# A change to a kernel

A Trainium2 kernel in raw Bass. Each change is traced through the code before it is run; then its result is given, and at the end why.

## The inputs

From the reference program:

~~~python
D_MODEL = 1024
BATCH = 1
SEQ = 256
DEPTH = 2
DEC_BATCH = 8
DEC_SEQ = 8
PAST_LEN = 2048
PAGE_SIZE = 128
A_HEADS = 8
A_HEAD_DIM = 64
A_WIDTH = A_HEADS * A_HEAD_DIM
DECAY_LORA = 64
AAA_LORA = 64
GATE_LORA = 128
A_PROJ = 3 * A_WIDTH + DECAY_LORA + AAA_LORA + GATE_LORA
B_BLOCKS = 8
B_WIDTH = 512
B_BLOCK = B_WIDTH // B_BLOCKS
CONV_W = 4
LRU_C = 8.0
C_HEADS = 4
C_KDIM = 128
C_VDIM = 128
C_KWIDTH = C_HEADS * C_KDIM
C_WIDTH = C_HEADS * C_VDIM
CHUNK = 64
N_IN = A_PROJ + 2 * B_WIDTH + 2 * C_KWIDTH + 2 * C_WIDTH + 3 * D_MODEL
D_FF = 2816
RMS_EPS = 1e-6
GN_EPS = 64e-5
kernel_name = 'hybrid_rwkv7_rglru_hgrn2_decode_step'
~~~

The reference program's inputs, by name, type and shape:

~~~text
x_prompt: float32 [1, 256, 1024]
x_sample: float32 [8, 8, 1024]
state_rwkv: float32 [2, 8, 8, 64, 64]
state_shift: float32 [2, 8, 1792]
state_lru: float32 [2, 8, 512]
state_conv: float32 [2, 8, 3, 512]
state_hgrn: float32 [2, 8, 4, 128, 128]
ffn1_pre_g: float32 [2, 1024]
ffn1_post_g: float32 [2, 1024]
ffn1_wg: float32 [2, 1024, 2816]
ffn1_wu: float32 [2, 1024, 2816]
ffn1_wd: float32 [2, 2816, 1024]
mix_pre_g: float32 [2, 1024]
mix_post_g: float32 [2, 1024]
w_in: float32 [2, 1024, 7936]
rwkv_mu: float32 [2, 1792]
rwkv_w0: float32 [2, 512]
rwkv_w2: float32 [2, 64, 512]
rwkv_a0: float32 [2, 512]
rwkv_a2: float32 [2, 64, 512]
rwkv_g2: float32 [2, 128, 512]
rwkv_k_k: float32 [2, 512]
rwkv_k_a: float32 [2, 512]
rwkv_r_k: float32 [2, 8, 64]
rwkv_ln_g: float32 [2, 512]
rwkv_ln_b: float32 [2, 512]
lru_conv_w: float32 [2, 4, 512]
lru_conv_b: float32 [2, 512]
lru_wa: float32 [2, 8, 64, 64]
lru_ba: float32 [2, 512]
lru_wx: float32 [2, 8, 64, 64]
lru_bx: float32 [2, 512]
lru_lam: float32 [2, 512]
hgrn_lb_logits: float32 [2, 512]
hgrn_norm_g: float32 [2, 512]
proj_a: float32 [2, 512, 1024]
proj_b: float32 [2, 512, 1024]
proj_c: float32 [2, 512, 1024]
w_out: float32 [2, 1024, 1024]
ffn2_pre_g: float32 [2, 1024]
ffn2_post_g: float32 [2, 1024]
ffn2_wg: float32 [2, 1024, 2816]
ffn2_wu: float32 [2, 1024, 2816]
ffn2_wd: float32 [2, 2816, 1024]
~~~

## The kernel

This version passes the check below. Parts that the changes do not touch are left out, as marked.

~~~python
from contextlib import ExitStack
import numpy as np
import concourse.bass as bass
from concourse import mybir
F32 = mybir.dt.float32
F32R = mybir.dt.float32r
U32 = mybir.dt.uint32
ALU = mybir.AluOpType
ACT = mybir.ActivationFunctionType
AX = mybir.AxisListType
P = 128
D = 1024
KD = D // P
L = 2
TP = 256
NB = 8
TS = 8
T = TP + NB * TS
DFF = 2816
KF = DFF // P
CH = 64
NCH = T // CH
HP = 4
BLK = 2048
EPS = 1e-6
GN_EPS = 64e-5
EM05 = float(np.exp(-0.5))
B_F1, B_A, B_B, B_C, B_G0, B_G1, B_PROJ, B_OUT, B_F2, NBLK = 0, 34, 42, 46, 54, 58, 66, 72, 76, 110
NFF = 2 * (B_A - B_F1)
Q_F1, Q_A, Q_B, Q_C, Q_G0, Q_G1, Q_PROJ, Q_OUT, Q_F2, NPAIR = 0, 26, 34, 38, 46, 50, 58, 70, 74, 100
A_ORDER = (0, 2, 4, 1, 3, 5)
def mixer_order():
    low_rank = [B_A + 6, B_A + 7]
    a = [B_A + i for i in A_ORDER]
    turns = [b for p in range(HP) for b in (B_C + 2 * p, B_C + 2 * p + 1, B_B + p)]
    return low_rank + a + turns
H_A, H_PROJ, H_OUT, NHALF = 2, 14, 26, 34
def half_block(h):
    if h < H_A:
        return B_A + h, 0
    h0, b = (H_A, B_A + 2) if h < H_PROJ else (H_PROJ, B_PROJ)
    return b + (h - h0) // 2, (h - h0) % 2
def last_half(j):
    if j < B_A + 2:
        return j - B_A
    return H_A + 2 * (j - B_A - 2) + 1 if j < B_B else H_PROJ + 2 * (j - B_PROJ) + 1
def half_homes():
    first = [("P0", "P3"), ("P1", "P4"), ("P2", "P5"), ("WA0", "WA1")]
    last = [("WB0", "LO"), ("WB1", "SS"), ("WA0", "U0"), ("WA1", "U1")]
    homes = [("WA0", "WA1")]
    homes += [first[(h - 1) % 4] for h in range(1, H_PROJ)]
    homes += [last[(h - H_PROJ) % 4] for h in range(H_PROJ, NHALF)]
    return homes
HOMES = half_homes()
PARAMS = [("ffn1_pre_g", 8), ("ffn1_post_g", 8), ("mix_pre_g", 8), ("mix_post_g", 8), ("ffn2_pre_g", 8),
# ... lines 56 to 58 left out
PCOL = {}
# ... lines 60 to 63 left out
NPARAM = _n
# ... lines 65 to 90 left out
CONST_AT = constants()[1]
NCONST = sum(w for _, w in CONST_AT.values())
def trunk(nc, xT, wstream, smallw, params, logits, consts, st_shift, st_rwkv, st_lru, st_conv, st_hgrn,
          yT, o_shift, o_rwkv, o_lru, o_conv, o_hgrn):
    ctx = ExitStack()
    with ctx:
        def sb(name, *shape):
            return ctx.enter_context(nc.sbuf_tensor(name, [P, *shape], F32))
        def shared(name, *shape, views=(), whole=()):
            with ExitStack() as before:
                split = [before.enter_context(nc.sbuf_tensor(n, [P, *s], F32R)) for n, s in views]
            for n, s in whole:
                with ExitStack() as before:
                    split.append(before.enter_context(nc.sbuf_tensor(n, [P, *s], F32R)))
            return sb(name, *shape), *split
        def sem(name):
            return ctx.enter_context(nc.semaphore(name))
        cst = sb("cst", NCONST)
        def const(name, *shape):
            a, w = CONST_AT[name]
            v = cst[:, a:a + w]
            return v.rearrange("p (a b) -> p a b", a=shape[0]) if shape else v
        ident, ones, blk, istack = const("ident"), const("ones"), const("blk"), const("istack")
# ... lines 114 to 127 left out
        lgt = sb("lgt", 4, 4)
        lbc = sb("lbc", 2, 4)
        E = sb("E", 5, NCH, P)
        YE = sb("YE", NCH, P)
# ... lines 132 to 166 left out
        def chunks(v):
            return v.rearrange("p (c s) -> p c s", c=NCH)
# ... lines 169 to 174 left out
        def streams(v):
            return v.rearrange("p (b v) -> p b v", b=NB)
# ... lines 177 to 190 left out
        XPW = 3 + TP + NB * (3 + TS)
# ... lines 192 to 203 left out
        def full_half(h):
            j, c = half_block(h)
            if h < H_A:
                return raw[j % 2][:, 0:KD * P].rearrange("p (k n) -> p k n", k=KD)
            if H_PROJ <= h < H_OUT:
                return raw[j % 2][:, :].rearrange("p (k n) -> p k n", k=4)[:, :, 256 * c:256 * c + 256]
            return raw[j % 2][:, :].rearrange("p (k n) -> p k n", k=KD)[:, :, P * c:P * c + P]
        def split_half(h):
            return [rooms[r].rearrange("p (k n) -> p k n", k=4 if H_PROJ <= h < H_OUT else KD) for r in HOMES[h]]
        dps = ctx.enter_context(nc.psum_tensor("dps", [P, 4, 512], F32))
        mx = ctx.enter_context(nc.psum_tensor("mx", [P, 4, 512], F32))
        mx01 = mx[:, 0:2, :].rearrange("p b n -> p (b n)")
        mx23 = mx[:, 2:4, :].rearrange("p b n -> p (b n)")
        names = """const_loaded lg_loaded x_loaded prm_loaded prm_ready sw_loaded shift_loaded lru_loaded ss_loaded hs_loaded
        block_done full_done half_done half_hi half_lo branch_hi branch_lo merged_hi merged_lo x_new sq_ready hi_ready lo_ready uf_ready uh_ready sum_done rt_ready u_ready h_ready
        lgexp_in lgexp_out zero_ready eps_ready pl_ready pa_ready pbc_ready lora_in_ready lora_act_ready lora_done lora_ready
        kk0_ready kksq_ready kn_done norm_ready rkr_ready rk_done rkv_ready cumm_ready gam_ready ve_ready
        e_ready abq_done abq_ready tok_done tok_ready ao_ready z_done z_ready pt_done t_ready
        p_done pn_ready u_done uc_ready s_done s_ready y_done ye_ready sp_done spn_ready sy_done su_done
        suc_ready sst_done ye4_ready yt_done yt_ready mean_done dev_ready devsq_ready var_done sd_ready oa_ready
        ss_stored ssn_ready shift_stored shift_out_ready
        xc_ready lg_done lgate_ready spln_ready lam_ready a_ready b2_ready bs_ready ob_ready
        lru_out_ready lru_stored
        hsig_ready hq_ready att_done qk_ready ht_done ht_ready hkt_ready hst1_done hst1_ready
        hb_ready hst_done o_done osq_ready om_done osd_ready oc_ready hs_stored hsn_ready
        merged_ready y_stored lru_free ss_free hs_free""".split()
        S = {n: sem(n) for n in names}
        w_loaded = [sem("w_loaded0"), sem("w_loaded1")]
        pair_free = [sem("pair_free0"), sem("pair_free1")]
        def pcol(name, i, n=1):
            a = PCOL[name]
            return prm[:, a + i:a + i + n] if isinstance(i, int) else prm[:, bass.ds(i + a, n)]
        def tiles_at(t, i, n):
            return t[:, i:i + n, :] if isinstance(i, int) else t[:, bass.ds(i, n), :]
        def tile_at(t, i):
            return t[:, i, :] if isinstance(i, int) else t[:, bass.ds(i, 1), :].rearrange("p a t -> p (a t)")
        def wait_block(eng, l, f, j):
            eng.wait_ge(S["block_done"], l * NFF + (j + (B_A * f + 3)))
        def wait_half(eng, l, h):
            eng.wait_ge(S["half_done"], l * NHALF + (h + 1))
        def wait_full(eng, l, j):
            eng.wait_ge(S["full_done"], l * (B_PROJ - B_B) + (j - B_B + 1))
        block = ctx.enter_context(nc.Block())
        @block.sync
        def _(sp):
            sp.dma_start(x[:, :, :], xT).then_inc(S["x_loaded"], 16)
            sp.dma_start(cst[:, :], consts).then_inc(S["const_loaded"], 16)
            def load(l, i, b, s):
                sp.dma_start(raw[s][:, :], wstream[bass.ds(l * NBLK + i * 2 + (b + s), 1), :, :]
                             .rearrange("a p n -> (a p) n")).then_inc(w_loaded[s], 16)
            def raw_free(l, j):
                if j < B_A + 2:
                    sp.wait_ge(S["lo_ready"], l * NFF + (j + 1))
                elif j < B_B + 2 or j >= B_PROJ + 2:
                    sp.wait_ge(S["half_lo"], l * NHALF + (last_half(j - 2) + 1))
                else:
                    wait_full(sp, l, j - 2)
            for l in range(L):
                with sp.Fori(0, B_A // 2) as i:
                    for s in range(2):
                        sp.wait_ge(S["lo_ready"], l * NFF + i * 2 + (s + 1))
                        load(l, i, 0, s)
                order = mixer_order()
                for j in range(B_A, B_G0):
                    s = j % 2
                    raw_free(l, j)
                    load(l, 0, order[j - B_A] - s, s)
                for j in range(B_G0, B_F2 + 2):
                    raw_free(l, j)
                    load(l, 0, j - j % 2, j % 2)
                with sp.Fori(0, B_A // 2 - 1) as i:
                    for s in range(2):
                        sp.wait_ge(S["lo_ready"], l * NFF + i * 2 + (B_A + 2 + s + 1))
                        load(l, i, B_F2 + 2, s)
            sp.wait_ge(S["x_new"], (3 * L + 1) * 4)
            sp.dma_start(yT, x[:, :, :]).then_inc(S["y_stored"], 16)
            sp.wait_ge(S["y_stored"], 16)
        @block.gpsimd
        def _(pool):
            pool.dma_start(prm_all[:, :, :], params.rearrange("l p n -> p l n")).then_inc(S["prm_loaded"], 16)
            pool.dma_start(lg[:, :, :], logits).then_inc(S["lg_loaded"], 16)
            for free in ("lru_free", "ss_free", "hs_free"):
                pool.sem_inc(S[free], 1)
            def lay(t, l):
                return t[bass.ds(l, 1)]
            for l in range(L):
                pool.wait_ge(S["x_new"], l * 12 + 4)
                pool.dma_start(sw[:, :, :], lay(smallw, l).rearrange("a p k n -> (a p) k n"))\
                    .then_inc(S["sw_loaded"], 16)
                pool.dma_start(shift_in[:, :, :], lay(st_shift, l).rearrange("a p k n -> (a p) k n"))\
                    .then_inc(S["shift_loaded"], 16)
                pool.dma_start(lru_in[:, :, :], lay(st_lru, l).rearrange("a p k n -> (a p) k n"))\
                    .then_inc(S["lru_loaded"], 16)
                pool.dma_start(conv_in[:, :, :, :].rearrange("p k b n -> p k (b n)"),
                               lay(st_conv, l).rearrange("a p k n -> (a p) k n")).then_inc(S["lru_loaded"], 16)
                pool.wait_ge(S["pa_ready"], l * 2 + 2)
                nc.gpsimd.tensor_copy(shift_out[:, :, 0:1], pa[:, :, TP - 1:TP])
# ... lines 301 to 326 left out
                for p in range(4):
                    n = l * 4 + p
                    pool.wait_ge(S["oc_ready"], n + 1)
                    pool.dma_start(hs[:, :, :], st_hgrn[bass.ds(n, 1)].rearrange("a p b v -> (a p) b v"))\
                        .then_inc(S["hs_loaded"], 16)
                    pool.wait_ge(S["hsn_ready"], n + 1)
                    pool.dma_start(o_hgrn[bass.ds(n, 1), :, 0:1, :].rearrange("a p b v -> (a p) (b v)"), hst[:, 1, :])\
# ... lines 334 to 339 left out
            pool.wait_ge(S["lru_stored"], 32 * L)
            pool.wait_ge(S["ss_stored"], 32 * HP * L)
            pool.wait_ge(S["hs_stored"], 32 * 4 * L)
        @block.tensor
        def _(pe):
            pe.sem_inc(S["block_done"], 2)
            pe.wait_ge(S["const_loaded"], 16)
            def block_in(l, half, s):
                pe.wait_ge(w_loaded[s], (l * (NBLK // 2) + half) * 16 + 16)
            def pair_wait(l, qhalf, s):
                pe.wait_ge(pair_free[s], l * (NPAIR // 2) + qhalf + 1)
            def product(out, h, k, n0, src, first, last):
                wh, wl = split_half(h)
                hi, lo_ = src
                for i, (w, v) in enumerate(((wh, hi), (wh, lo_), (wl, hi))):
                    m = pe.matmul(out, w[:, k, n0:n0 + P], v[:, k, :], start=first and i == 0,
                                  stop=last and i == 2, skip_group_check=True)
                return m
            def half_tiles(l, h, fresh=False):
                j, c = half_block(h)
                pe.wait_ge(S["half_lo"], l * NHALF + (h + 1))
                if c == 0:
                    pair_wait(l, (Q_A + j - B_A) // 2, j % 2)
                for k in range(KD):
                    if fresh and k % 2 == 0:
                        u_wait(l, 1, k)
                    m = product(dps[:, 2 * (j % 2) + c, 0:T], h, k, 0, (uh, ul), k == 0, k == KD - 1)
                m.then_inc(S["half_done"], 1)
            def two_halves(l, h):
                half_tiles(l, h)
                half_tiles(l, h + 1)
# ... lines 371 to 380 left out
                        m = pe.matmul(dps[:, 2 * s + c, 0:T], w[:, k, c * P:(c + 1) * P], u[:, k, :],
                                      start=k == 0, stop=k == KD - 1, skip_group_check=True)
                        if i % 16 == 15:
                            m.then_inc(S["full_done"], 1)
                    done[0] += n
                return some
            def norm_sum(l, idx, turns=range(4)):
                for j in turns:
                    pe.wait_ge(S["sq_ready"], l * 24 + (4 * idx + j + 1))
                    for k in (2 * j, 2 * j + 1):
                        m = pe.matmul(mx[:, 3, 0:T], ones, sq[:, k, :], start=k == 0, stop=k == KD - 1,
                                      skip_group_check=True)
                    if j == 3:
                        m.then_inc(S["sum_done"], 1)
            def u_wait(l, n, k):
                pe.wait_ge(S["u_ready"], l * 12 + (4 * n + k // 2 + 1))
            def split_tiles(s, kt, hi, lo_, half, first=True, last=True, k0=0, fresh=None):
                wh, wl = (v[s][:, 0:kt * 256].rearrange("p (k n) -> p k n", k=kt) for v in (whi, wlo))
                for c in range(2):
                    for k in range(kt):
                        if fresh and c == 0 and k % 2 == 0:
                            u_wait(*fresh, k)
                        for i, (w, v) in enumerate(((wh, hi), (wh, lo_), (wl, hi))):
                            m = pe.matmul(dps[:, 2 * half + c, 0:T], w[:, k, c * P:(c + 1) * P], v[:, k0 + k, :],
                                          start=first and k == 0 and i == 0, stop=last and k == kt - 1 and i == 2,
                                          skip_group_check=True)
                return m
            def ffn(l, b, q, f):
                def split_in(i, j):
                    pe.wait_ge(S["lo_ready"], l * NFF + i * 2 + (B_A * f + j + 3))
                norm_sum(l, 4 * f)
                with pe.Fori(0, KF // 2) as i:
                    for s in range(2):
                        split_in(i, s)
                        pair_wait(l, i + q // 2, s)
                        split_tiles(s, KD, uh[:, :, :], ul[:, :, :], s, fresh=None if s else (l, 2 * f))\
                            .then_inc(S["block_done"], 1)
                for j in range(12):
                    half, part = j // 3, j % 3
                    pe.wait_ge(S["lo_ready"], l * NFF + (B_A * f + KF + j + 3))
                    if part == 0:
                        pair_wait(l, (q + KF + half) // 2, half % 2)
                    pe.wait_ge(S["h_ready"], l * 22 + (11 * f + 1 + (4, 8, 11)[part]))
                    split_tiles(j % 2, 8 if part < 2 else 6, hfh, hfl, half % 2, first=part == 0, last=part == 2,
                                k0=8 * part).then_inc(S["block_done"], 1)
                    if j in (4, 7, 10):
                        norm_sum(l, 4 * f + 1, (j // 3 - 1,))
                norm_sum(l, 4 * f + 1, (3,))
            def key_sums(l, p):
                n = l * HP + p
                pe.wait_ge(S["kksq_ready"], n + 1)
                pe.matmul(mx[:, 3, 0:T], blk, kksq, start=True, stop=True).then_inc(S["kn_done"], 1)
                pe.wait_ge(S["rkr_ready"], n + 1)
                pe.matmul(mx[:, 1, 0:T], blk, rkr, start=True, stop=True).then_inc(S["rk_done"], 1)
            def attention(l, p, chunks_):
                n = l * HP + p
                for c in chunks_:
                    if c >= 2:
                        pe.wait_ge(S["abq_ready"], n * 5 + (c - 1))
                    pe.matmul(mx[:, c % 2, 0:256], E[:, 2, c, :], E[:, 0:2, c, :], start=True, stop=True,
                              skip_group_check=True)
                    pe.matmul(mx[:, c % 2, 256:512], E[:, 3, c, :], E[:, 0:2, c, :], start=False, stop=True,
                              skip_group_check=True).then_inc(S["abq_done"], 1)
# ... lines 444 to 490 left out
                def y_part(c):
                    return mx[:, 2, c * CH:(c + 1) * CH]
# ... lines 493 to 551 left out
            def hgrn_head(l, p):
                n = l * 4 + p
                SPAN = [(0, P), (P, 2 * P), (2 * P, T)]
# ... lines 555 to 595 left out
                dense_part(3)
                pe.wait_ge(S["osq_ready"], n + 1)
                pe.matmul(mx[:, 2, 0:T], ones, osq, start=True, stop=True).then_inc(S["om_done"], 1)
                dense_part(13)
            for l in range(L):
                ffn(l, B_F1, Q_F1, 0)
                norm_sum(l, 2)
                for h in range(H_A):
                    half_tiles(l, h, fresh=h == 0)
                def low_rank(kind):
                    if kind:
                        pe.wait_ge(S["lora_ready"], l * 3 + kind)
                    else:
                        pe.wait_ge(S["sw_loaded"], l * 16 + 16)
                        pe.wait_ge(S["lora_act_ready"], l + 1)
                    a, b, which = ((0, CH, 0), (CH, P, 0), (0, P, 1))[kind]
                    src = gate_in if kind == 2 else bb
                    for j in range(4):
                        m = pe.matmul(mx[:, j, 0:T], sw[a:b, which, j * P:(j + 1) * P], src[a:b, :], start=True, stop=True)
                    m.then_inc(S["lora_done"], 1)
# ... lines 616 to 669 left out
                norm_sum(l, 3, (3,))
                ffn(l, B_F2, Q_F2, 1)
        @block.scalar
        def _(act):
            def fn(out, in_, f, **kw):
                return nc.scalar.activation(out, in_, f, **kw)
            act.wait_ge(S["const_loaded"], 16)
            act.wait_ge(S["zero_ready"], 2)
            act.wait_ge(S["eps_ready"], 2)
            act.wait_ge(S["x_loaded"], 16)
            act.wait_ge(S["lgexp_in"], 1)
            fn(lgt[:, 2:4, :], lgt[:, 0:2, :], ACT.Exp).then_inc(S["lgexp_out"], 1)
            def root(l, idx):
                act.wait_ge(S["sum_done"], l * 6 + (idx + 1))
                fn(rt[:, :], mx[:, 3, 0:T], ACT.Sqrt, scale=1.0 / D, bias=epst[:, 0:1]).then_inc(S["rt_ready"], 1)
            def norm(l, idx):
                for j in range(4):
                    act.wait_ge(S["x_new"], l * 12 + (4 * (idx // 2) + j + 1))
                    fn(sq[:, 2 * j:2 * j + 2, :], x[:, 2 * j:2 * j + 2, :], ACT.Square).then_inc(S["sq_ready"], 1)
                root(l, idx)
            def split_u(l, n):
                for j in range(4):
                    act.wait_ge(S["uf_ready"], l * 12 + (4 * n + j + 1))
                    fn(uh[:, 2 * j:2 * j + 2, :], u[:, 2 * j:2 * j + 2, :], ACT.Copy)\
                        .then_inc(S["uh_ready"], 1)
            def read_squared(s, k):
                src = dps[:, 2 * s:2 * s + 2, 0:T]
                fn(sq[:, k:k + 2, :], src, ACT.Square).then_inc(S["sq_ready"], 1)
                fn(ho[:, k:k + 2, :], src, ACT.Copy).then_inc(pair_free[s], 1)
            def split_hi(l, i, j, s, f):
                act.wait_ge(w_loaded[s], (l * (NBLK // 2) + i + ((0, B_F2)[f] + j) // 2) * 16 + 16)
                wait_block(act, l, f, i * 2 + (j - 2))
                fn(whi[s][:, :], raw[s][:, :], ACT.Copy).then_inc(S["hi_ready"], 1)
            def read_pair(l, j, s, dst, f, n=2):
                if j < B_B:
                    wait_half(act, l, last_half(j))
                else:
                    wait_full(act, l, j)
                return fn(dst, dps[:, 2 * s:2 * s + n, 0:T], f)
            def ffn(l, b, f):
                if f:
                    wait_half(act, l, H_OUT - 1)
                for s in range(2):
                    split_hi(l, 0, s, s, f)
                norm(l, 4 * f)
                split_u(l, 2 * f)
                with act.Fori(0, KF // 2) as i:
                    act.wait_ge(S["h_ready"], l * 22 + i + (11 * f + 1))
                    wait_block(act, l, f, i * 2)
                    fn(gs[:, :, :], dps[:, 0:2, 0:T], ACT.Silu).then_inc(pair_free[0], 1)
                    for s in range(2):
                        split_hi(l, i, 2 + s, s, f)
                for j in range(12):
                    if j % 3 == 2:
                        wait_block(act, l, f, KF + j)
                        read_squared(j // 3 % 2, j // 3 * 2)
                    if j < 10:
                        split_hi(l, 0, KF + j + 2, j % 2, f)
                    elif f == 0 and j == 10:
                        high(l, 0)
                root(l, 4 * f + 1)
                if f == 0:
                    high(l, 1)
                    high(l, 2)
            def high(l, h):
                j, c = half_block(h)
                if c == 0:
                    act.wait_ge(w_loaded[j % 2], (l * (NBLK // 2) + j // 2) * 16 + 16)
                if h == 0:
                    act.wait_ge(S["hs_free"], l * 4 + 1)
                elif h == 1:
                    wait_block(act, l, 0, B_A - 1)
                elif h == H_PROJ:
                    act.wait_ge(S["lg_done"], l * 2 + 2)
                elif h == H_PROJ + 2:
                    act.wait_ge(S["hs_free"], l * 4 + 5)
                if 4 <= h < H_PROJ or h >= H_PROJ + 4:
                    wait_half(act, l, h - 4)
                fn(split_half(h)[0], full_half(h), ACT.Copy).then_inc(S["half_hi"], 1)
            def key_square(n):
                act.wait_ge(S["kk0_ready"], n + 1)
                fn(kksq, kk0, ACT.Square).then_inc(S["kksq_ready"], 1)
            def key_norm(n):
                act.wait_ge(S["kn_done"], n + 1)
                fn(nrm, mx[:, 3, 0:T], ACT.Sqrt).then_inc(S["norm_ready"], 1)
            def decays(n):
                act.wait_ge(S["cumm_ready"], n + 1)
                fn(gam, cum, ACT.Exp)
                fn(igam, cum, ACT.Exp, scale=-1.0)
                fn(gamm, cumm, ACT.Exp).then_inc(S["gam_ready"], 1)
                for h in range(2):
                    r = slice(CH * h, CH * h + CH)
                    m = fn(E[r, 4, :, r], chunks(xs[r, 2, :]), ACT.Copy)
                m.then_inc(S["ve_ready"], 1)
            def read_turn(l, p, i):
                j, t = B_B + 3 * p + i, 8 + 4 * p + 2 * i if i < 2 else 2 * p
                read_pair(l, j, j % 2, pbc[:, t:t + 2, :], ACT.Copy).then_inc(pair_free[j % 2], 1)
# ... lines 767 to 795 left out
            def head_functions(l, p):
                for dst, t in ((sgq, 8), (sgf, 12), (sgz, 20)):
                    fn(dst, tile_at(pbc, p + t), ACT.Sigmoid)
                fn(hv, tile_at(pbc, p + 16), ACT.Copy).then_inc(S["hsig_ready"], 1)
            def hgrn_head(l, p, more):
# ... lines 801 to 804 left out
                if more:
                    act.wait_ge(S["hq_ready"], n + 1)
                    head_functions(l, p + 1)
                if p < 2:
                    src = oa if p == 0 else ob
                    fn(branch_hi[p], src[:, :, :], ACT.Copy).then_inc(S["branch_hi"], 1)
                elif p == 3:
                    high(l, H_PROJ)
                    high(l, H_PROJ + 1)
                act.wait_ge(S["ht_done"], n * 2 + 2)
                fn(kt3[:, 0:2, :], mx[:, 3, 0:2 * P].rearrange("p (c v) -> p c v", c=2), ACT.Copy)
                fn(kt3[0:CH, 2, :], mx[0:CH, 3, 2 * P:3 * P], ACT.Copy).then_inc(S["ht_ready"], 1)
                act.wait_ge(S["o_done"], n + 1)
                fn(osb, mx[:, 3, 0:T], ACT.Copy)
                fn(osq, mx[:, 3, 0:T], ACT.Square).then_inc(S["osq_ready"], 1)
                act.wait_ge(S["om_done"], n + 1)
                fn(hrt, mx[:, 2, 0:T], ACT.Sqrt, scale=1.0 / P, bias=epst[:, 0:1]).then_inc(S["osd_ready"], 1)
                for s in range(2):
                    read_pair(l, p * 2 + (B_G1 + s), s, tiles_at(gate, p * 4 + 8 + 2 * s, 2), ACT.Sigmoid)\
                        .then_inc(pair_free[s], 1)
            for l in range(L):
                ffn(l, B_F1, 0)
                act.wait_ge(S["prm_ready"], l + 1)
                norm(l, 2)
                split_u(l, 1)
# ... lines 830 to 845 left out
                def read_a(i):
                    t = 2 * A_ORDER[i]
                    s = i % 2
                    read_pair(l, B_A + 2 + i, s, pa[:, t:t + 2, :], ACT.Copy).then_inc(pair_free[s], 1)
                    if i == 2 or i == 5:
                        act.drain().then_inc(S["pa_ready"], 1)
                    if i < 4:
                        high(l, 7 + 2 * i)
                    if i < 3:
                        high(l, 8 + 2 * i)
                def read_low_rank(kind):
                    act.wait_ge(S["lora_done"], l * 3 + (kind + 1))
                    for j in range(4):
                        dst, src = lo[:, 4 * kind + j, :], mx[:, j, 0:T]
                        if kind < 2:
                            m = fn(dst, src, ACT.Sigmoid, bias=pcol(("rwkv_w0", "rwkv_a0")[kind], j))
                        else:
                            m = fn(dst, src, ACT.Copy)
                    m.then_inc(S["lora_ready"], 1)
# ... lines 865 to 904 left out
                    hgrn_head(l, p, p < 3)
                high(l, H_PROJ + 2)
                high(l, H_PROJ + 3)
                act.wait_ge(S["oc_ready"], l * 4 + 5)
                fn(branch_hi[2], oc[:, :, :], ACT.Copy).then_inc(S["branch_hi"], 1)
                for h in range(H_PROJ + 4, H_OUT + 4):
                    high(l, h)
                    if h >= H_OUT:
                        k = 2 * (h - H_OUT)
                        act.wait_ge(S["merged_ready"], l * 4 + (h - H_OUT + 1))
                        fn(merged_hi[:, k:k + 2, :], merged[:, k:k + 2, :], ACT.Copy).then_inc(S["merged_hi"], 1)
                for j in range(4):
                    if j < 2:
                        high(l, H_OUT + 4 + 2 * j)
                        high(l, H_OUT + 5 + 2 * j)
                    wait_half(act, l, last_half(B_OUT + j))
                    read_squared(j % 2, 2 * j)
                root(l, 3)
                ffn(l, B_F2, 1)
        @block.vector
        def _(dve):
            def tt(out, a, b, op):
                return nc.vector.tensor_tensor(out, a, b, op)
            def mul(out, a, b):
                return nc.vector.tensor_tensor(out, a, b, ALU.mult)
            def stt(out, in0, scalar, in1, op0, op1):
                return nc.vector.scalar_tensor_tensor(out=out, in0=in0, scalar=scalar, in1=in1, op0=op0, op1=op1)
            def ts(out, in0, s1, op0, s2=None, op1=None):
                if op1 is None:
                    return nc.vector.tensor_scalar(out, in0, s1, None, op0)
                return nc.vector.tensor_scalar(out, in0, s1, s2, op0, op1)
            fence = dve.drain
            dve.sem_inc(S["x_new"], 4)
# ... lines 938 to 941 left out
            dve.sem_inc(pair_free[0], 1)
            dve.sem_inc(pair_free[1], 1)
            nc.vector.memset(epst[:, 0:1], EPS).then_inc(S["eps_ready"], 1)
            nc.vector.memset(epst[:, 1:2], GN_EPS).then_inc(S["eps_ready"], 1)
            nc.vector.memset(E[:, :, :, :], 0.0).then_inc(S["zero_ready"], 1)
            nc.vector.memset(YE[:, :, :], 0.0).then_inc(S["zero_ready"], 1)
            dve.wait_ge(S["const_loaded"], 16)
            dve.wait_ge(S["lg_loaded"], 16)
            dve.wait_ge(S["prm_loaded"], 16)
            tt(lgt[:, 2, :], lg[:, 0, :], lg[:, 1, :], ALU.max)
            fence()
            for i in range(L):
                m = tt(lgt[:, i, :], lg[:, i, :], lgt[:, 2, :], ALU.subtract)
            m.then_inc(S["lgexp_in"], 1)
            dve.wait_ge(S["lgexp_out"], 1)
            tt(lgt[:, 0, :], lgt[:, 2, :], lgt[:, 3, :], ALU.add)
            fence()
            nc.vector.reciprocal(lgt[:, 1, :], lgt[:, 0, :])
            nc.vector.memset(lbt[:, 0, :], 0.0)
            fence()
            mul(lbt[:, 1, :], lgt[:, 3, :], lgt[:, 1, :])
            dve.wait_ge(S["x_loaded"], 16)
            fence()
            def low_half(l, h):
                hi, lo_ = split_half(h)
                dve.wait_ge(S["half_hi"], l * NHALF + (h + 1))
                if h == H_PROJ + 1:
                    dve.wait_ge(S["ss_free"], (l + 1) * HP + 1)
                elif h == H_PROJ + 2:
                    wait_full(dve, l, B_PROJ - 1)
                tt(lo_, full_half(h), hi.bitcast(F32), ALU.subtract).then_inc(S["half_lo"], 1)
            def norm_in(l, idx, gname):
                dve.wait_ge(S["rt_ready"], l * 6 + (idx + 1))
                nc.vector.reciprocal(rs[:, :], rt[:, :])
                fence()
                def low(j):
                    k = slice(2 * j, 2 * j + 2)
                    dve.wait_ge(S["uh_ready"], l * 12 + (2 * idx + j + 1))
                    tt(ul[:, k, :], u[:, k, :], uh[:, k, :].bitcast(F32), ALU.subtract).then_inc(S["u_ready"], 1)
                for j in range(4):
                    for k in (2 * j, 2 * j + 1):
                        m = stt(u[:, k, :], x[:, k, :], pcol(gname, k), rs[:, :], ALU.mult, ALU.mult)
                    m.then_inc(S["uf_ready"], 1)
                    if j:
                        low(j - 1)
                low(3)
            def norm_out(l, idx, gname, step):
                dve.wait_ge(S["rt_ready"], l * 6 + (idx + 1))
                nc.vector.reciprocal(rs[:, :], rt[:, :])
                fence()
                for j in range(4):
                    for k in (2 * j, 2 * j + 1):
                        stt(ho[:, k, :], ho[:, k, :], pcol(gname, k), rs[:, :], ALU.mult, ALU.mult)
                    fence()
                    k = slice(2 * j, 2 * j + 2)
                    stt(x[:, k, :], ho[:, k, :], step, x[:, k, :], ALU.mult, ALU.add).then_inc(S["x_new"], 1)
            def ffn(l, b, f):
                names = (("ffn1_pre_g", "ffn1_post_g"), ("ffn2_pre_g", "ffn2_post_g"))[f]
                q = (Q_F1, Q_F2)[f]
                def split_lo(i, j, s):
                    dve.wait_ge(S["hi_ready"], l * NFF + i * 2 + (B_A * f + j + 1))
                    tt(wlo[s][:, :], raw[s][:, :], whi[s][:, :].bitcast(F32), ALU.subtract).then_inc(S["lo_ready"], 1)
                for s in range(2):
                    split_lo(0, s, s)
                norm_in(l, 4 * f, names[0])
                with dve.Fori(0, KF // 2) as i:
                    split_lo(i, 2, 0)
                    dve.wait_ge(pair_free[0], l * (NPAIR // 2) + i + (q // 2 + 2))
                    wait_block(dve, l, f, i * 2 + 1)
                    mul(h32, dps[:, 2:4, 0:T], gs[:, :, :]).then_inc(pair_free[1], 1)
                    fence()
                    nc.vector.tensor_copy(tiles_at(hfh, i * 2, 2), h32)
                    fence()
                    tt(tiles_at(hfl, i * 2, 2), h32, tiles_at(hfh, i * 2, 2).bitcast(F32), ALU.subtract)
                    dve.drain().then_inc(S["h_ready"], 1)
                    split_lo(i, 3, 1)
                for j in range(2, 12):
                    split_lo(0, KF + j, j % 2)
                if f == 0:
                    low_half(l, 0)
                norm_out(l, 4 * f + 1, names[1], 0.5)
# ... lines 1023 to 1047 left out
            def half(kind, h, a, b):
                r = slice(CH * h, CH * h + CH)
                return mul(E[r, kind, :, r], chunks(a[r, :]), chunks(b[r, :]))
# ... lines 1051 to 1085 left out
            def masks(l, p, chunks_):
                n = l * HP + p
                for c in chunks_:
                    dve.wait_ge(S["abq_done"], n * 5 + (c + 1))
                    mask = mask_p if c < NCH - 1 else mask_s
                    mul(abq[:, c, :, :].rearrange("p (a k) s -> p a (k s)", a=2),
                        mx[:, c % 2, :].rearrange("p (a m) -> p a m", a=2),
                        mask.unsqueeze(1).to_broadcast([P, 2, 2 * P])).then_inc(S["abq_ready"], 1)
# ... lines 1094 to 1098 left out
                def level_part(li):
                    nch = NCH if li <= 2 else NCH - 1
                    return mul(ao[li % 2][:, 0:nch, :], abq[:, 0:nch, 0, :],
                               level[:, li, :].unsqueeze(1).to_broadcast([P, nch, P]))
# ... lines 1103 to 1155 left out
                def own_stream(src):
                    mul(tmpb, streams(src), maskb)
                    fence()
                    nc.vector.tensor_reduce(ps1[:, :], tmpb.rearrange("p b v -> p v b"), AX.X, ALU.add)
                    fence()
# ... lines 1161 to 1261 left out
            def low_branch(l, br):
                src = (oa, ob, oc)[br]
                dve.wait_ge(S["branch_hi"], l * 3 + (br + 1))
                tt(branch_lo[br], src[:, :, :], branch_hi[br].bitcast(F32), ALU.subtract).then_inc(S["branch_lo"], 1)
            def hgrn_head(l, p):
# ... lines 1267 to 1276 left out
                def keep(mask, bank, small=True):
                    mask = mask.bitcast(U32)
                    nc.vector.copy_predicated(att[:, 0:TP].rearrange("p (c t) -> p c t", c=2),
                                              mask.unsqueeze(1).to_broadcast([P, 2, P]),
                                              mx[:, bank, 0:TP].rearrange("p (c t) -> p c t", c=2))
                    if small:
                        nc.vector.copy_predicated(att[0:CH, TP:T], mask[0:CH, 0:CH], mx[0:CH, bank, TP:T])
# ... lines 1284 to 1286 left out
                    def part(v, which):
                        return v[:, 0:e].rearrange("p (n w) -> p n w", w=2 * h)[:, :, which * h:which * h + h]
                    def edge(v, which):
                        last = v[:, 0:e].rearrange("p (n w) -> p n w", w=2 * h)[:, :, which * h + h - 1:which * h + h]
                        return last.to_broadcast([P, e // (2 * h), h])
# ... lines 1292 to 1314 left out
                glast = pre[:, TP:T].rearrange("p (b t) -> p b t", b=NB)[:, :, TS - 1:TS]
                dve.wait_ge(S["hs_loaded"], n * 16 + 16)
                mul(hsn[:, :, :], hs[:, :, :], glast.to_broadcast([P, NB, P]))
                dve.wait_ge(S["hst1_done"], n + 1)
                nc.vector.tensor_copy(hst[:, 0, :], mx[:, 2, 0:P])
                fence()
                stt(hst[:, 1, :], hst[:, 0, :], pre[:, TP - 1:TP], mx[:, 2, P:2 * P], ALU.mult, ALU.add)\
                    .then_inc(S["hst1_ready"], 1)
                dve.wait_ge(S["hst_done"], n + 1)
                tt(hsn[:, :, :], hsn[:, :, :], streams(mx01), ALU.add).then_inc(S["hsn_ready"], 1)
                if p in (1, 2):
                    low_branch(l, p - 1)
                elif p == 3:
                    low_half(l, H_PROJ)
                    low_half(l, H_PROJ + 1)
                dve.wait_ge(S["osd_ready"], n + 1)
                nc.vector.reciprocal(hrs, hrt)
                fence()
                mul(osb, osb, hrs)
                fence()
                stt(tile_at(oc, p), osb, pcol("hgrn_norm_g", p), gzs, ALU.mult, ALU.mult).then_inc(S["oc_ready"], 1)
                fence()
            for l in range(L):
                nc.vector.tensor_copy(prm[:, :], tile_at(prm_all, l)).then_inc(S["prm_ready"], 1)
                ffn(l, B_F1, 0)
                low_half(l, 1)
                low_half(l, 2)
                norm_in(l, 2, "mix_pre_g")
                low_half(l, 3)
                low_half(l, 4)
                ts(spc[:, 3, :], pcol("lru_lam", 0, 4), -1.0, ALU.mult, 0.0, ALU.max)
                fence()
# ... lines 1347 to 1351 left out
                dve.wait_ge(S["pl_ready"], l + 1)
                dve.wait_ge(S["shift_loaded"], l * 16 + 16)
                token_shift(l, pa, 12, 2, None).then_inc(S["lora_in_ready"], 1)
                for h in range(5, 11):
# ... lines 1356 to 1377 left out
                for p in range(4):
                    hgrn_head(l, p)
                def low_merged(i):
                    k = slice(2 * i, 2 * i + 2)
                    dve.wait_ge(S["merged_hi"], l * 4 + (i + 1))
                    tt(merged_lo[:, k, :], merged[:, k, :], merged_hi[:, k, :].bitcast(F32), ALU.subtract)\
                        .then_inc(S["merged_lo"], 1)
                low_half(l, H_PROJ + 2)
                low_half(l, H_PROJ + 3)
                low_branch(l, 2)
                for h in range(H_PROJ, H_OUT):
                    br, i, part = (h - H_PROJ) // 4, (h - H_PROJ) % 4, h % 2
                    k = slice(2 * i, 2 * i + 2)
                    wait_half(dve, l, h)
                    dst = merged[:, k, :] if br == 0 else xs[:, 0:2, :]
                    mul(dst, dps[:, 2 * part:2 * part + 2, 0:T], gate[:, 8 * br + 2 * i:8 * br + 2 * i + 2, :])\
                        .then_inc(pair_free[part], 1)
                    if br:
                        fence()
                        m = tt(merged[:, k, :], merged[:, k, :], xs[:, 0:2, :], ALU.add)
                        if br == 2:
                            m.then_inc(S["merged_ready"], 1)
                        fence()
                    low_half(l, h + 4)
                    if br == 2 and i:
                        low_merged(i - 1)
                low_merged(3)
                for h in range(H_OUT + 4, NHALF):
                    low_half(l, h)
                norm_out(l, 3, "mix_post_g", 1.0)
                ffn(l, B_F2, 1)
def tiles_first(a, n):
    a = a.reshape(a.shape[0], n, P, *a.shape[2:])
    return np.moveaxis(a, 2, 1)
def weight_blocks(w, k_parts, width, l):
    w = w[l].reshape(w.shape[1] // P, P, w.shape[2])
    out = []
    for c in range(0, w.shape[2], width):
        k = 0
        for kt in k_parts:
            part = np.moveaxis(w[k:k + kt, :, c:c + width], 0, 1).reshape(P, -1)
            blk = np.zeros((P, BLK), np.float32)
            blk[:, :part.shape[1]] = part
            out.append(blk)
            k += kt
    return out
def kernel(**inputs):
    import concourse.bacc as _bacc
    from concourse.bass_utils import run_bass_kernel_spmd as _run
    I = {k: np.asarray(v) for k, v in inputs.items()}
# ... lines 1428 to 1467 left out
    args = {k: nc.dram_tensor(f"in_{k}", v.shape, F32, kind="ExternalInput").ap() for k, v in arrays.items()}
    args.update({k: nc.dram_tensor(f"out_{k}", s, F32, kind="ExternalOutput").ap() for k, s in outs.items()})
# ... lines 1470 to 1484 left out
~~~

## The check

Each version is built for the chip and then run in the instruction-level simulator with its race detector on. The run must end, and the outputs must be finite and agree with the reference within bounds. A version can fail by a data race, a semaphore race, a deadlock, NaN or inf, wrong values, a read of memory that it has not written, or a refusal by the build. The simulator fills memory that was never written with NaN and refuses most reads of bytes that still belong to an earlier tile. The race detector takes semaphore waits and drains, with what follows from them, as order. Queue order serves between TensorE's matmuls and transposes, except in the row-tile case below; on another engine it does not order a compute instruction's write after an earlier compute instruction's read, whatever the distance. It also counts as data races, when nothing orders them, two engines on one PSUM bank and 32-partition quadrant, reads included; two matmuls from different row tiles of one tiling mode into one bank and quadrant; and two Pool instructions in which different Q7 cores both read or both write the same 16 partitions, the cores being counted from each operand's start partition. A wait on an engine's compute instruction covers its earlier compute instructions. Most reads of SBUF or PSUM bytes last written under another tensor's name are refused, padding included.

## Change 1, to the kernel above

~~~diff
--- before.py
+++ after.py
@@ -214,7 +214,7 @@
         mx = ctx.enter_context(nc.psum_tensor("mx", [P, 4, 512], F32))
         mx01 = mx[:, 0:2, :].rearrange("p b n -> p (b n)")
         mx23 = mx[:, 2:4, :].rearrange("p b n -> p (b n)")
-        names = """const_loaded lg_loaded x_loaded prm_loaded prm_ready sw_loaded shift_loaded lru_loaded ss_loaded hs_loaded
+        names = """ones_loaded const_loaded lg_loaded prm_loaded prm_ready sw_loaded shift_loaded lru_loaded ss_loaded hs_loaded
         block_done full_done half_done half_hi half_lo branch_hi branch_lo merged_hi merged_lo x_new sq_ready hi_ready lo_ready uf_ready uh_ready sum_done rt_ready u_ready h_ready
         lgexp_in lgexp_out zero_ready eps_ready pl_ready pa_ready pbc_ready lora_in_ready lora_act_ready lora_done lora_ready
         kk0_ready kksq_ready kn_done norm_ready rkr_ready rk_done rkv_ready cumm_ready gam_ready ve_ready
@@ -228,6 +228,7 @@
         hb_ready hst_done o_done osq_ready om_done osd_ready oc_ready hs_stored hsn_ready
         merged_ready y_stored lru_free ss_free hs_free""".split()
         S = {n: sem(n) for n in names}
+        x_loaded = [sem(f"x_loaded{j}") for j in range(4)]
         w_loaded = [sem("w_loaded0"), sem("w_loaded1")]
         pair_free = [sem("pair_free0"), sem("pair_free1")]
         def pcol(name, i, n=1):
@@ -246,8 +247,9 @@
         block = ctx.enter_context(nc.Block())
         @block.sync
         def _(sp):
-            sp.dma_start(x[:, :, :], xT).then_inc(S["x_loaded"], 16)
-            sp.dma_start(cst[:, :], consts).then_inc(S["const_loaded"], 16)
+            sp.dma_start(cst[:, 0:2 * P], consts[:, 0:2 * P]).then_inc(S["ones_loaded"], 16)
+            for j in range(4):
+                sp.dma_start(x[:, 2 * j:2 * j + 2, :], xT[:, 2 * j:2 * j + 2, :]).then_inc(x_loaded[j], 16)
             def load(l, i, b, s):
                 sp.dma_start(raw[s][:, :], wstream[bass.ds(l * NBLK + i * 2 + (b + s), 1), :, :]
                              .rearrange("a p n -> (a p) n")).then_inc(w_loaded[s], 16)
@@ -259,7 +261,11 @@
                 else:
                     wait_full(sp, l, j - 2)
             for l in range(L):
-                with sp.Fori(0, B_A // 2) as i:
+                if l == 0:
+                    for s in range(2):
+                        load(0, 0, 0, s)
+                    sp.dma_start(cst[:, 2 * P:NCONST], consts[:, 2 * P:NCONST]).then_inc(S["const_loaded"], 16)
+                with sp.Fori(1 - l, B_A // 2) as i:
                     for s in range(2):
                         sp.wait_ge(S["lo_ready"], l * NFF + i * 2 + (s + 1))
                         load(l, i, 0, s)
@@ -287,7 +293,7 @@
             def lay(t, l):
                 return t[bass.ds(l, 1)]
             for l in range(L):
-                pool.wait_ge(S["x_new"], l * 12 + 4)
+                pool.wait_ge(S["sum_done"], l * 6 + 1)
                 pool.dma_start(sw[:, :, :], lay(smallw, l).rearrange("a p k n -> (a p) k n"))\
                     .then_inc(S["sw_loaded"], 16)
                 pool.dma_start(shift_in[:, :, :], lay(st_shift, l).rearrange("a p k n -> (a p) k n"))\
@@ -343,7 +349,7 @@
         @block.tensor
         def _(pe):
             pe.sem_inc(S["block_done"], 2)
-            pe.wait_ge(S["const_loaded"], 16)
+            pe.wait_ge(S["ones_loaded"], 16)
             def block_in(l, half, s):
                 pe.wait_ge(w_loaded[s], (l * (NBLK // 2) + half) * 16 + 16)
             def pair_wait(l, qhalf, s):
@@ -384,6 +390,9 @@
                             m.then_inc(S["full_done"], 1)
                     done[0] += n
                 return some
+            def keep_busy(n):
+                for _ in range(n):
+                    pe.matmul(mx[:, 0, 0:T], ident, cst[:, 0:T], start=True, stop=True)
             def norm_sum(l, idx, turns=range(4)):
                 for j in turns:
                     pe.wait_ge(S["sq_ready"], l * 24 + (4 * idx + j + 1))
@@ -408,7 +417,9 @@
             def ffn(l, b, q, f):
                 def split_in(i, j):
                     pe.wait_ge(S["lo_ready"], l * NFF + i * 2 + (B_A * f + j + 3))
+                keep_busy(10)
                 norm_sum(l, 4 * f)
+                keep_busy(7)
                 with pe.Fori(0, KF // 2) as i:
                     for s in range(2):
                         split_in(i, s)
@@ -599,7 +610,11 @@
                 dense_part(13)
             for l in range(L):
                 ffn(l, B_F1, Q_F1, 0)
+                if l == 0:
+                    pe.wait_ge(S["const_loaded"], 16)
+                keep_busy(10)
                 norm_sum(l, 2)
+                keep_busy(7)
                 for h in range(H_A):
                     half_tiles(l, h, fresh=h == 0)
                 def low_rank(kind):
@@ -673,19 +688,19 @@
         def _(act):
             def fn(out, in_, f, **kw):
                 return nc.scalar.activation(out, in_, f, **kw)
-            act.wait_ge(S["const_loaded"], 16)
             act.wait_ge(S["zero_ready"], 2)
             act.wait_ge(S["eps_ready"], 2)
-            act.wait_ge(S["x_loaded"], 16)
-            act.wait_ge(S["lgexp_in"], 1)
-            fn(lgt[:, 2:4, :], lgt[:, 0:2, :], ACT.Exp).then_inc(S["lgexp_out"], 1)
             def root(l, idx):
                 act.wait_ge(S["sum_done"], l * 6 + (idx + 1))
                 fn(rt[:, :], mx[:, 3, 0:T], ACT.Sqrt, scale=1.0 / D, bias=epst[:, 0:1]).then_inc(S["rt_ready"], 1)
-            def norm(l, idx):
+            def squares(l, idx):
                 for j in range(4):
                     act.wait_ge(S["x_new"], l * 12 + (4 * (idx // 2) + j + 1))
+                    if l == idx == 0:
+                        act.wait_ge(x_loaded[j], 16)
                     fn(sq[:, 2 * j:2 * j + 2, :], x[:, 2 * j:2 * j + 2, :], ACT.Square).then_inc(S["sq_ready"], 1)
+            def norm(l, idx):
+                squares(l, idx)
                 root(l, idx)
             def split_u(l, n):
                 for j in range(4):
@@ -709,9 +724,18 @@
             def ffn(l, b, f):
                 if f:
                     wait_half(act, l, H_OUT - 1)
-                for s in range(2):
-                    split_hi(l, 0, s, s, f)
-                norm(l, 4 * f)
+                start = l == f == 0
+                if start:
+                    squares(l, 0)
+                    act.wait_ge(S["lgexp_in"], 1)
+                    fn(lgt[:, 2:4, :], lgt[:, 0:2, :], ACT.Exp).then_inc(S["lgexp_out"], 1)
+                    split_hi(l, 0, 0, 0, f)
+                    root(l, 0)
+                    split_hi(l, 0, 1, 1, f)
+                else:
+                    for s in range(2):
+                        split_hi(l, 0, s, s, f)
+                    norm(l, 4 * f)
                 split_u(l, 2 * f)
                 with act.Fori(0, KF // 2) as i:
                     act.wait_ge(S["h_ready"], l * 22 + i + (11 * f + 1))
@@ -808,9 +832,6 @@
                 if p < 2:
                     src = oa if p == 0 else ob
                     fn(branch_hi[p], src[:, :, :], ACT.Copy).then_inc(S["branch_hi"], 1)
-                elif p == 3:
-                    high(l, H_PROJ)
-                    high(l, H_PROJ + 1)
                 act.wait_ge(S["ht_done"], n * 2 + 2)
                 fn(kt3[:, 0:2, :], mx[:, 3, 0:2 * P].rearrange("p (c v) -> p c v", c=2), ACT.Copy)
                 fn(kt3[0:CH, 2, :], mx[0:CH, 3, 2 * P:3 * P], ACT.Copy).then_inc(S["ht_ready"], 1)
@@ -819,6 +840,9 @@
                 fn(osq, mx[:, 3, 0:T], ACT.Square).then_inc(S["osq_ready"], 1)
                 act.wait_ge(S["om_done"], n + 1)
                 fn(hrt, mx[:, 2, 0:T], ACT.Sqrt, scale=1.0 / P, bias=epst[:, 0:1]).then_inc(S["osd_ready"], 1)
+                if p == 3:
+                    high(l, H_PROJ)
+                    high(l, H_PROJ + 1)
                 for s in range(2):
                     read_pair(l, p * 2 + (B_G1 + s), s, tiles_at(gate, p * 4 + 8 + 2 * s, 2), ACT.Sigmoid)\
                         .then_inc(pair_free[s], 1)
@@ -908,11 +932,13 @@
                 act.wait_ge(S["oc_ready"], l * 4 + 5)
                 fn(branch_hi[2], oc[:, :, :], ACT.Copy).then_inc(S["branch_hi"], 1)
                 for h in range(H_PROJ + 4, H_OUT + 4):
-                    high(l, h)
+                    if h < H_OUT + 3:
+                        high(l, h)
                     if h >= H_OUT:
                         k = 2 * (h - H_OUT)
                         act.wait_ge(S["merged_ready"], l * 4 + (h - H_OUT + 1))
                         fn(merged_hi[:, k:k + 2, :], merged[:, k:k + 2, :], ACT.Copy).then_inc(S["merged_hi"], 1)
+                high(l, H_OUT + 3)
                 for j in range(4):
                     if j < 2:
                         high(l, H_OUT + 4 + 2 * j)
@@ -945,7 +971,6 @@
             nc.vector.memset(epst[:, 1:2], GN_EPS).then_inc(S["eps_ready"], 1)
             nc.vector.memset(E[:, :, :, :], 0.0).then_inc(S["zero_ready"], 1)
             nc.vector.memset(YE[:, :, :], 0.0).then_inc(S["zero_ready"], 1)
-            dve.wait_ge(S["const_loaded"], 16)
             dve.wait_ge(S["lg_loaded"], 16)
             dve.wait_ge(S["prm_loaded"], 16)
             tt(lgt[:, 2, :], lg[:, 0, :], lg[:, 1, :], ALU.max)
@@ -960,7 +985,8 @@
             nc.vector.memset(lbt[:, 0, :], 0.0)
             fence()
             mul(lbt[:, 1, :], lgt[:, 3, :], lgt[:, 1, :])
-            dve.wait_ge(S["x_loaded"], 16)
+            for j in range(4):
+                dve.wait_ge(x_loaded[j], 16)
             fence()
             def low_half(l, h):
                 hi, lo_ = split_half(h)
@@ -1001,9 +1027,13 @@
                 def split_lo(i, j, s):
                     dve.wait_ge(S["hi_ready"], l * NFF + i * 2 + (B_A * f + j + 1))
                     tt(wlo[s][:, :], raw[s][:, :], whi[s][:, :].bitcast(F32), ALU.subtract).then_inc(S["lo_ready"], 1)
-                for s in range(2):
-                    split_lo(0, s, s)
+                start = l == f == 0
+                split_lo(0, 0, 0)
+                if not start:
+                    split_lo(0, 1, 1)
                 norm_in(l, 4 * f, names[0])
+                if start:
+                    split_lo(0, 1, 1)
                 with dve.Fori(0, KF // 2) as i:
                     split_lo(i, 2, 0)
                     dve.wait_ge(pair_free[0], l * (NPAIR // 2) + i + (q // 2 + 2))
@@ -1324,9 +1354,6 @@
                 tt(hsn[:, :, :], hsn[:, :, :], streams(mx01), ALU.add).then_inc(S["hsn_ready"], 1)
                 if p in (1, 2):
                     low_branch(l, p - 1)
-                elif p == 3:
-                    low_half(l, H_PROJ)
-                    low_half(l, H_PROJ + 1)
                 dve.wait_ge(S["osd_ready"], n + 1)
                 nc.vector.reciprocal(hrs, hrt)
                 fence()
@@ -1337,6 +1364,8 @@
             for l in range(L):
                 nc.vector.tensor_copy(prm[:, :], tile_at(prm_all, l)).then_inc(S["prm_ready"], 1)
                 ffn(l, B_F1, 0)
+                if l == 0:
+                    dve.wait_ge(S["const_loaded"], 16)
                 low_half(l, 1)
                 low_half(l, 2)
                 norm_in(l, 2, "mix_pre_g")
@@ -1382,8 +1411,8 @@
                     dve.wait_ge(S["merged_hi"], l * 4 + (i + 1))
                     tt(merged_lo[:, k, :], merged[:, k, :], merged_hi[:, k, :].bitcast(F32), ALU.subtract)\
                         .then_inc(S["merged_lo"], 1)
-                low_half(l, H_PROJ + 2)
-                low_half(l, H_PROJ + 3)
+                for h in range(H_PROJ, H_PROJ + 4):
+                    low_half(l, h)
                 low_branch(l, 2)
                 for h in range(H_PROJ, H_OUT):
                     br, i, part = (h - H_PROJ) // 4, (h - H_PROJ) % 4, h % 2
@@ -1398,10 +1427,13 @@
                         if br == 2:
                             m.then_inc(S["merged_ready"], 1)
                         fence()
-                    low_half(l, h + 4)
-                    if br == 2 and i:
-                        low_merged(i - 1)
+                    if br == 2 and i > 1:
+                        low_merged(i - 2)
+                    if br < 2 or i < 3:
+                        low_half(l, h + 4)
+                low_merged(2)
                 low_merged(3)
+                low_half(l, H_OUT + 3)
                 for h in range(H_OUT + 4, NHALF):
                     low_half(l, h)
                 norm_out(l, 3, "mix_post_g", 1.0)
~~~

### Trace

1. The hunks, in order.
   - Names: `ones_loaded` is added and `x_loaded` becomes four semaphores.
   - SP: `cst[:, 0:256]` is loaded first, then x in four parts. Blocks 0 and 1 follow, then `cst[:, 256:NCONST]`. The layer 0 loop starts at 1.
   - Pool: the layer loads wait for `sum_done` instead of `x_new`.
   - PE: the opening wait becomes `ones_loaded`. `keep_busy` is added, writing `mx` bank 0 from `ident` and `cst[:, 0:T]`. It is called around the norm sums, and `const_loaded` is awaited after the first ffn.
   - ACT: the opening waits on consts and x go. `squares` is split out and the start order changes. `high(H_PROJ)` and `high(H_PROJ + 1)` move later, and `high(H_OUT + 3)` moves behind the merged copies.
   - DVE: the const wait moves and x is awaited in four parts. `split_lo(0, 1, 1)` moves at the start. The low halves from `H_PROJ` and the `low_merged` turns shift.

2. SP loads. The old loop at i=0 waited for `lo_ready` 1 and 2 before blocks 0 and 1. That initial credit lies in the left-out DVE lines, but the old first trips need 1 and 2 before any split exists. The new code loads both blocks into fresh `raw[0]` and `raw[1]`, which nobody has touched. Next comes i=1: s=0 waits for 3 and s=1 for 4, each met by the split of blocks 0 and 1. The last trip, i=16, waits for 33 and 34. For l=1 the range is 0 to 16 as before. Increments per `w_loaded` stay at one per pair, 55 per layer. This closes by count.

3. x in four parts. ACT squares part j after `x_loaded[j]` reaches 16, and `x_new` starts at 4. Each DMA has its own semaphore, so no sum of partial increments can pass a wait. DVE waits for all four before `norm_in` reads or `norm_out` writes x. PE reads only `sq`. Closed.

4. Start order between ACT and DVE. ACT does squares, the wait on `lgexp_in`, Exp, split_hi 0, root, split_hi 1, split_u. DVE increments `lgexp_in` after lg and prm only, waits for `lgexp_out`, then runs split_lo 0 (`hi_ready` 1) and norm_in (`rt_ready` 1). Its low(0) waits for `uh_ready` 1. ACT reaches that after split_hi 1, which needs only `w_loaded[1]` at 16 and the initial block credit of 2. DVE then does split_lo 1 at `hi_ready` 2. PE meets `lo_ready` 3 and then 4. There is no cycle.

5. `keep_busy` and its operands. The constants are `T = TP + NB * TS` = 256 + 64 = 320. The helper is `pe.matmul(mx[:, 0, 0:T], ident, cst[:, 0:T], start=True, stop=True)`. The shape fits one bank, at 1280 of 2048 bytes, and both operands are F32 in SBUF. The moving operand reads columns 0 to 319 of `cst`. The awaited DMA writes `cst[:, 0:2 * P]`, columns 0 to 255. Does anything cover columns 256 to 319 for the first call? Those 64 columns, 256 bytes per partition, are written by the DMA that increments `const_loaded`. PE waits for that semaphore only under `if l == 0` after `ffn(0, ...)` returns. The first `keep_busy(10)` runs inside that ffn, before `norm_sum`, right after the wait for `ones_loaded` 16.

6. Could another wait carry the order? `ones_loaded` rises with its own DMA alone. The const DMA is issued after four x DMAs and two block loads. The Trainium skill's DMA page states that DMAs are not ordered by queue and only the full semaphore count shows landing. The later `keep_busy(7)` follows `sq_ready`, which comes from ACT squares that wait only for x and `x_new`. That call is no better ordered. So PE reads and the DMA writes the same bytes with no order either way. SP has no wait ahead of the const DMA, so it is issued early and can be in flight while the ten matmuls run. Had the bytes not been written, the read also meets NaN fill, and that NaN stays in `mx` bank 0. This is a real fault on every run; the harmless purpose of the product does not order it.

7. `mx` bank 0 against other users. Root reads bank 3 and DVE in ffn reads `dps`, so neither shares bank 0. Before `norm_sum(l, 2)` the earlier bank 0 users are in the previous layer or earlier heads, whose reads precede the merged projections that PE has awaited through `half_lo`. After `keep_busy(7)`, `low_rank` writes bank 0 on PE itself with start set, in queue order, from the same row tile for the full-width kind. Kinds 0 and 1 use 64-row operands, but the 128-row halves of `half_tiles` lie between. No second fault is seen.

8. Position of ones. `constants` is left out, so whether `ident` and `ones` fill columns 0 to 255 is not printed. The overrun to 320 does not depend on it.

9. Moved halves at H_PROJ=14. ACT's high(14) waits for `lg_done` and block 66 loaded, which needs `full_done` for block 64. PE reaches block 64 on pair credit from p=2, not from the p=3 reads now behind high(14). DVE's low halves 14 to 17 come after all heads and keep `half_lo` in sequence. No cycle is visible; part of hgrn_head is left out.

10. Merged tail. DVE at h=24 (i=2) runs low_merged(0), needing `merged_hi` 1. ACT gives that after high(26), which needs `half_done` 23, and DVE has already passed that count. At h=25 it runs low_merged(1), needing `merged_hi` 2, after high(27) at `half_done` 24. ACT's copy 3 needs `merged_ready` 4, given at h=25 before low_merged(2) and (3). High(29) follows, then low_half(29). The counts of `half_hi` and `half_lo` remain in order, so this closes.

11. Pool's wait. `sum_done` at 6l+1 follows `x_new` at 12l+4 through the squares, so the loads start no earlier than before. Closed.

12. Weighing. The one certain fault is the read of `cst` columns 256 to 319 in the first `keep_busy`, unordered with the DMA write. It comes almost at the start. The race description holds on every schedule, while the reading as never-written memory depends on the times. The forecast is a data race, with an unwritten read as the near alternative.

Verdict before the run: it fails with a data race (chance of passing: 4 in 100).

### Result

The version read memory that it had not written, or went out of bounds.

~~~text
RuntimeError: Attempt to read data for sbuf tensor cst (id: 6) accessed memory that's partially uninitialized
~~~

## Trying a fix

Steps 5 and 6 found this fault. The message's `cst` is the moving operand `cst[:, 0:T]`, columns 0 to 319, while `ones_loaded` covers only 0 to 255. The product must stay inside the awaited columns; trimming `keep_busy` does that and leaves the early loads as they are.

~~~diff
--- before.py
+++ after.py
@@ -393,5 +393,5 @@
             def keep_busy(n):
                 for _ in range(n):
-                    pe.matmul(mx[:, 0, 0:T], ident, cst[:, 0:T], start=True, stop=True)
+                    pe.matmul(mx[:, 0, 0:2 * P], ident, cst[:, 0:2 * P], start=True, stop=True)
             def norm_sum(l, idx, turns=range(4)):
                 for j in turns:
~~~

Every `keep_busy` call now reads only the 256 columns that PE has awaited through `ones_loaded`, and its output has the same 256 columns in bank 0. No semaphore count changes. The remaining risk is a fault that the early stop hid: `ident` and `ones` likely fill those columns, but `constants` is left out, and the moved halves and merged turns pass by count only in the printed lines. Chance of passing: 87 in 100.

The patched version passed the check.

The pass bears out the cause; it was not run on a chip. The patch cures the fault: each filler product reads only awaited columns. It gives up 64 of 320 columns per product, also in calls after the `const_loaded` wait. The forecast's guess that `ident` and `ones` fill the first 256 columns fits the pass, as both are read before that wait. The moved halves and merged turns were not tested alone.

## Why change 1 failed

The rule comes from the stated check: most reads of unwritten memory are refused and an unordered read is a data race, so each operand that a DMA of SP loads must lie inside what its reader's waits, with what follows from them, cover. Before the change one DMA loaded all of `cst` under `const_loaded`, and PE opened with a wait for its full count, so any slice was safe. The split ended that. The message names no instruction, but the patch changes only the `keep_busy` matmul, so the refused read was there; its first call is the likely one.

On a chip the read is unordered too, as the DMA page gives order only through the full semaphore count. The product is scratch in `mx` bank 0. `low_rank` rewrites the same 320 columns with `start=True`, and no printed line reads them first, so likely only the checker objects; not run.

The trace in hindsight. Steps 5 and 6 found the right operand, columns and missing wait. Step 12 went wrong in its choice. The missing order does hold on every schedule, and the unwritten read does depend on the times, but the step chose the race without weighing them. The const DMA is the eighth that SP issues, while PE needs only the first DMA before its matmuls. The loads of x and the two blocks are issued ahead of it, so the missing columns were likely not yet written when PE read them. Step 6's own remark about NaN fill pointed there, but its clause that the NaN "stays in `mx` bank 0" is false: the check refuses the read, and `low_rank` would later rewrite those columns.

Step 7 closes weakly. It says the `half_tiles` matmuls "lie between" `keep_busy` and the 64-row `low_rank` products. To the race detector, matmuls in between do not by themselves order different row tiles. What clears this pair is the mode: `keep_busy` uses 128-row operands and kinds 0 and 1 use 64-row ones, while the check's row-tile case is for two matmuls of one tiling mode.

To carry over. When one load is split under two semaphores, compare the column range of every reader with the part that its waits, and what follows from them, cover. If the reader waits only for the first DMA and the missing part is issued well behind it, forecast an unwritten read ahead of a race.
